# A change to a kernel

A Trainium2 kernel in Tile for eight cores. Each change is traced through the code before it is run; then its result is given, and at the end why.

## The inputs

From the reference program:

~~~python
D_MODEL = 1024
BATCH = 1
SEQ = 256
DEPTH = 2
N_MIXERS = 2
A_HEADS = 8
A_HEAD_DIM = D_MODEL // A_HEADS
MOBA_BLOCK = 256
MOBA_TOPK = 3
MOBA_QCHUNK = 64
R_HEADS = 4
R_QK_DIM = D_MODEL // R_HEADS
R_V_DIM = 2 * D_MODEL // R_HEADS
R_CHUNK = 128
D_FF = 4 * D_MODEL
ROPE_THETA = 10000.0
EPS = 1e-6
NEG = -1e30
N_A = (DEPTH + 1) // 2
N_R = DEPTH // 2
kernel_name = "moba_retention_hybrid_trunk"
_drawn_inputs = setup_float32
def setup_float32(seed: int = 0) -> dict:
    key = jax.random.key(0)
    ks = jax.random.split(key, 12)
    f32 = jnp.float32
    D = D_MODEL
    return {
        "x": jax.random.normal(ks[0], (BATCH, SEQ, D), f32),
        "norm_mix_g": 1.0 + 0.05 * jax.random.normal(ks[1], (DEPTH, D), f32),
        "norm_mlp_g": 1.0 + 0.05 * jax.random.normal(ks[2], (DEPTH, D), f32),
        "a_w_qkv": jax.random.normal(ks[3], (N_A, D, 3 * D), f32) * D ** -0.5,
        "a_q_gain": 1.0 + 0.05 * jax.random.normal(ks[4], (N_A, A_HEAD_DIM), f32),
        "a_k_gain": 1.0 + 0.05 * jax.random.normal(ks[5], (N_A, A_HEAD_DIM), f32),
        "a_w_o": jax.random.normal(ks[6], (N_A, D, D), f32) * D ** -0.5,
        "r_w_in": jax.random.normal(ks[7], (N_R, D, 6 * D), f32) * D ** -0.5,
        "r_w_out": jax.random.normal(ks[8], (N_R, 2 * D, D), f32) * (2 * D) ** -0.5,
        "mlp_w1": jax.random.normal(ks[9], (DEPTH, D, D_FF), f32) * D ** -0.5,
        "mlp_w2": jax.random.normal(ks[10], (DEPTH, D_FF, D), f32) * D_FF ** -0.5,
    }
def setup_float32(seed=0):
    import zlib
    import numpy as np
    out = dict(_drawn_inputs(seed))
    spreads = {}
    factors = {'a_q_gain': 4.726, 'a_k_gain': 4.112}
    for name, (base, spread) in spreads.items():
        noise = np.random.default_rng([zlib.crc32(name.encode()), seed]).standard_normal(out[name].shape)
        drawn = base * np.exp(spread * noise) if base else spread * noise
        out[name] = __import__('jax').numpy.asarray(drawn.astype(out[name].dtype))
    for name, factor in factors.items():
        out[name] = (out[name] * factor).astype(out[name].dtype)
    return out
def setup_inputs():
    return {k: jnp.asarray(v).astype(jnp.bfloat16) for k, v in setup_float32(0).items()}
~~~

## The kernel

This version passes the check below.

~~~python
import numpy as np
import ml_dtypes
import concourse.bass as bass
from concourse.libnrt import PhysicalAddress
from concourse.replica_groups import get_dma_mask_from_physical, get_hbm_peer, logical_to_physical_core_id
from concourse import mybir
F32 = mybir.dt.float32
BF = mybir.dt.bfloat16
ALU = mybir.AluOpType
ACT = mybir.ActivationFunctionType
AX = mybir.AxisListType
P = 128
C8 = ("core_a", "core_b", "hbm")
EPS = 1e-6
THETA = 10000.0
def input_shard_spec():
    return {
        "norm_mlp_g": (None, C8),
        "a_w_o": (None, None, C8),
        "r_w_out": (None, C8, None),
        "mlp_w1": (None, None, C8),
        "mlp_w2": (None, C8, None),
    }
def _tables():
    pos = np.arange(256, dtype=np.float64)
    inv = THETA ** (-np.arange(64, dtype=np.float64) / 64)
    ang = (pos[:, None] * inv[None, :]).reshape(2, P, 64).transpose(1, 0, 2)
    rope_a = np.stack([np.cos(ang), np.sin(ang)], 2)
    inv = THETA ** (-np.arange(128, dtype=np.float64) / 128)
    ang = inv[:, None] * pos[None, :]
    rope_r = np.stack([np.cos(ang), np.sin(ang)], 1)
    s = np.arange(P)[:, None]
    t = np.arange(256)[None, :]
    dec = []
    for core in range(8):
        lg = np.log1p(-(2.0 ** (-5.0 - core // 2)))
        d = np.where(t >= s, np.exp(lg * np.maximum(t - s, 0)), 0.0) / 16.0
        dec.append(d)
    dec = np.concatenate(dec, 0)
    f = lambda a: np.ascontiguousarray(a, dtype=np.float32)
    return f(rope_a), f(rope_r), f(dec)
def kernel(tc, ins, outs):
    nc = tc.nc
    out = outs[0]
    V, S, G, T, SP = nc.vector, nc.scalar, nc.gpsimd, nc.tensor, nc.sync
    rope_a_np, rope_r_np, dec_np = _tables()
    d_rope_a = nc.inline_tensor(rope_a_np, name="rope_a")
    d_rope_r = nc.inline_tensor(rope_r_np, name="rope_r")
    d_dec = nc.inline_tensor(dec_np, name="decay")
    ET = mybir.EngineType
    TT = (0, 1)
    with (
        tc.sbuf_pool(name="sb", bufs=1) as sb,
        tc.psum_pool(name="ps", bufs=1) as ps,
        tc.manual_schedule(engines={ET.PE, ET.DVE, ET.Activation, ET.Pool, ET.SP}),
    ):
        def tile(shape, dt, name):
            return sb.tile(shape, dt, name=name)
        _n = [0]
        def psum(shape, dt=F32):
            _n[0] += 1
            return ps.tile(shape, dt, name=f"ps{_n[0]}", tag="b", bufs=7)
        xt = [tile([P, 1024], BF, f"xt{t}") for t in TT]
        gin = tile([8, P], BF, "gin")
        grow = tile([P, 256], BF, "grow")
        gow = tile([4, P], BF, "gow")
        wqkv = tile([P, 3, 8, P], BF, "wqkv")
        rope_a = [tile([P, 2, 64], F32, f"rope_a{t}") for t in TT]
        x0 = tile([P, 2, P], BF, "x0")
        wo = tile([P, 8, P], BF, "wo")
        w1 = [tile([P, 8, 512], BF, f"w1_{i}") for i in range(2)]
        w2 = [tile([P, 4, 1024], BF, f"w2_{i}") for i in range(2)]
        win = tile([P, 8, 768], BF, "win")
        wout = tile([P, 2, 1024], BF, "wout")
        rope_r = tile([P, 2, 256], F32, "rope_r")
        dec = tile([P, 256], F32, "dec")
        V.memset(grow[:], 0.0)
        load = SP.dma_start
        S.dma_start(out=xt[0][:], in_=ins["x"][0, 0:P, :])
        S.dma_start(out=gin[:], in_=ins["norm_mix_g"][0].rearrange("(k c) -> k c", c=P))
        S.dma_start(out=grow[0:1, P:256], in_=ins["a_k_gain"][0:1, :])
        S.preload_act_table_set("natural_log_exp_and_others")
        G.dma_start(out=rope_a[0][:], in_=d_rope_a[:, 0, :, :])
        G.dma_start(out=grow[0:1, 0:P], in_=ins["a_q_gain"][0:1, :])
        pid = SP.partition_id()
        ident_t = tile([P, P], BF, "ident")
        G.memset(ident_t[:], 0.0)
        G.affine_select(ident_t[:], ident_t[:], [[-1, P]], ALU.not_equal, 1.0, base=0, channel_multiplier=1)
        def load_w(j):
            load(
                out=wqkv[:, j],
                in_=ins["a_w_qkv"][0, :, bass.ds(pid * P + j * 1024, P)].rearrange("(k p) c -> p k c", p=P),
            )
        load_w(1)
        load_w(0)
        load(out=rope_a[1][:], in_=d_rope_a[:, 1, :, :])
        load(out=xt[1][:], in_=ins["x"][0, P : 2 * P, :])
        load_w(2)
        wz = tile([P, 512], BF, "wz")
        V.memset(wz[:], 0.0)
        pwarm = ps.tile([P, 512], F32, name="pwarm", tag="d", bufs=1)
        def warm(n, cols=512):
            for _ in range(n):
                T.matmul(pwarm[:, 0:cols], lhsT=wz[:, 0:P], rhs=wz[:, 0:cols], start=True, stop=True)
        mhalf1 = tile([P, 1], F32, "mhalf1")
        V.memset(mhalf1[:], -0.5)
        eps_c = tile([P, 1], F32, "eps_c")
        V.memset(eps_c[:], EPS)
        lnd_c = tile([P, 1], F32, "lnd_c")
        V.memset(lnd_c[:], float(-0.5 * np.log(128.0)))
        ones_c = tile([P, 1], BF, "ones_c")
        V.memset(ones_c[:], 1.0)
        one_r = tile([P, 2, P], BF, "one_r")
        V.memset(one_r[:, 0, :], 1.0)
        V.memset(one_r[:, 1, :], -1.0)
        V.memset(gow[:], 0.0)
        ones_b = tile([P, P], BF, "ones_b")
        G.memset(ones_b[:], 1.0)
        one8 = tile([P, 8], F32, "one8")
        V.memset(one8[:], 1.0)
        mask_t = tile([P, P], BF, "maskb")
        id32 = tile([P, P], F32, "id32")
        G.memset(mask_t[:], 0.0)
        G.affine_select(mask_t[:], mask_t[:], [[-1, P]], ALU.is_ge, -1e30, base=0, channel_multiplier=1)
        G.tensor_copy(id32[:], ident_t[:])
        ident, maskb = ident_t[:], mask_t[:]
        SYNC = mybir.DependencyInfo(mybir.DependencyClass.Sync, mybir.DependencyReason.DATA)
        def after(point, items):
            for dst, src in items:
                i = load(out=dst, in_=src)
                if point is not None:
                    tc.add_manual_dep(i.ins, point.ins.name, SYNC, reason="release")
        def chunks(dst, src, step):
            return [(dst[:, a : a + step], src[:, a : a + step]) for a in range(0, dst.shape[1], step)]
        L_w1 = [chunks(w1[i], ins["mlp_w1"][i].rearrange("(k p) f -> p k f", p=P), 1) for i in range(2)]
        def halves(dst, src):
            return [
                (dst[:, k, h * 512 : (h + 1) * 512], src[:, k, h * 512 : (h + 1) * 512])
                for k in range(dst.shape[1])
                for h in range(2)
            ]
        L_w2 = [halves(w2[i], ins["mlp_w2"][i].rearrange("(k p) f -> p k f", p=P)) for i in range(2)]
        wi = ins["r_w_in"][0]
        L_win = []
        mine_off = (pid % 2) * 1024 + (pid // 2) * 256
        for j, off in enumerate([mine_off, pid * 256 + 2048, pid * 256 + 4096]):
            L_win.append(
                [
                    (
                        win[:, k : k + 2, j * 256 : (j + 1) * 256],
                        wi[k * P : (k + 2) * P, bass.ds(off, 256)].rearrange("(k p) c -> p k c", p=P),
                    )
                    for k in (0, 2, 4, 6)
                ]
            )
        L_rope = [(rope_r[:], d_rope_r[:, :, :])]
        L_dec = [(dec[:], d_dec[bass.ds(pid * P, P), :])]
        L_wout = halves(wout, ins["r_w_out"][0].rearrange("(k p) f -> p k f", p=P))
        L_wo = chunks(wo, ins["a_w_o"][0].rearrange("(k p) c -> p k c", p=P), 4)
        L_gow = [
            (gow[0:2, :], ins["norm_mlp_g"][:, :]),
            (gow[2:3, :], ins["norm_mix_g"][1:2, bass.ds(pid * P, P)]),
            (x0[:], ins["x"][0, :, bass.ds(pid * P, P)].rearrange("(t p) c -> p t c", p=P)),
        ]
        after(None, L_gow + L_wo + L_w1[0][0:6])
        og = [tile([P, 8, P], BF, f"og{t}") for t in TT]
        xg = [[tile([P, 8, P], BF, f"xg{i}{t}") for t in TT] for i in range(3)]
        rg = [[tile([P, 8, P], BF, f"rg{i}{t}") for t in TT] for i in range(3)]
        sg = [[tile([P, 8], F32, f"sg{i}{t}") for t in TT] for i in range(3)]
        yg = [tile([P, 8], F32, f"yg{t}") for t in TT]
        fg = [tile([P, 8, P], BF, "fg0")]
        rh = [tile([P, 8, 64], BF, f"rh{h}") for h in range(2)]
        fh = [tile([P, 8, 64], BF, f"fh{h}") for h in range(2)]
        xo = tile([P, 2, 64], F32, "xo")
        rg[2].pop()
        qk = [tile([P, 2, 2, P], BF, f"qk{t}") for t in TT]
        recv = og + sum(xg, []) + sum(rg, []) + sum(sg, []) + yg + fg[0:1] + rh + qk + fh + [xo]
        with tc.collective(
            replica_groups=[list(range(8))], shared_outs=[b[:] for b in recv], sems=len(recv) + 3
        ) as cc:
            sem = {id(b): cc.sems[i] for i, b in enumerate(recv)}
            def gather(dst, src):
                pat = "R p f -> S p R f" if len(dst.shape) == 3 else "R p f -> S p (R f)"
                n = cc.remote_dma_broadcast_einops(dst[:], src, remote_sem=sem[id(dst)], repeat=pat)
                cc.wait_inc(sem[id(dst)], n, acquire=[dst[:]])
            def a2a(dst, src):
                n = cc.remote_dma_broadcast_einops(
                    dst[:], src, remote_sem=sem[id(dst)], rearrange="R p S f -> S p R f"
                )
                cc.wait_inc(sem[id(dst)], n, acquire=[dst[:]])
            def pair_exchange(t, src):
                m, done = sem[id(qk[t])], cc.sems[len(recv) + t]
                for arm in tc.SwitchCoreId([ET.Pool], n=128):
                    peer = get_hbm_peer(arm.pa)
                    dst = qk[t][:, arm.logical % 2]
                    cc.remote_dma_fused(
                        [
                            bass.RemoteDMATransfer(
                                dma_engine_mask=peer.peer_dma_mask,
                                src=src,
                                dsts=[
                                    bass.Dst(dst, rid=arm.pa.rid, pnc=arm.pa.pnc, write_sem=m.sem),
                                    bass.Dst(dst, rid=peer.peer_routing_id, pnc=peer.peer_pid, write_sem=m.sem),
                                ],
                            )
                        ],
                        local_sem=done,
                    )
                cc.wait_inc(m, 2 * 16, acquire=[qk[t][:]])
                cc.wait_inc(done, 16, acquire_for_writing=[src])
            def spread(src):
                m, done = sem[id(xo)], cc.sems[len(recv) + 2]
                for arm in tc.SwitchCoreId([ET.Pool], n=512):
                    rank = arm.logical % 8
                    chip = [
                        PhysicalAddress.from_phys(
                            logical_to_physical_core_id(arm.logical - rank + r, arm.node_id_4), node_id=arm.node_id_4
                        )
                        for r in range(8)
                    ]
                    masks = [[get_dma_mask_from_physical(a.phys, b.phys) for b in chip] for a in chip]
                    for c in range(2):
                        r = 2 * (rank % 4) + c
                        cc.remote_dma(
                            xo[:, rank // 4], src[:, 64 * c : 64 * c + 64], remote_sem=m,
                            pid=chip[r].pnc, routing_id=chip[r].rid, dma_engine_mask=masks[rank][r], local_sem=done,
                        )
                    sent = sum(bin(masks[rank][2 * (rank % 4) + c]).count("1") for c in range(2))
                    got = sum(bin(masks[o][rank]).count("1") for o in (rank // 2, 4 + rank // 2))
                    cc.wait_inc(m, got, acquire=[xo[:]])
                    cc.wait_inc(done, sent, acquire_for_writing=[src])
            gb = tile([P, 2, 2, P], F32, "gb")
            ctab = tile([P, 2, 2, P], F32, "ctab")
            stab = tile([P, 2, 2, P], F32, "stab")
            def gain_rows():
                pg = psum([P, 2, 2, P])
                g2 = grow[:].rearrange("p (j c) -> p j c", j=2)
                T.matmul(pg[:, :, 0, :], lhsT=one_r[:, 0, :], rhs=g2, start=True, stop=True)
                T.matmul(pg[:, :, 1, 0:64], lhsT=one_r[:, 1, :], rhs=g2[:, :, 64:128], start=True, stop=True)
                T.matmul(pg[:, :, 1, 64:128], lhsT=one_r[:, 0, :], rhs=g2[:, :, 0:64], start=True, stop=True)
                for j in (1, 0):
                    S.copy(gb[:, j], pg[:, j])
            def rope_table(E, t, j, v):
                tab = (ctab, stab)[v][:, j, t].rearrange("p (h c) -> p h c", h=2)
                E.tensor_tensor(
                    tab,
                    rope_a[t][:, v].unsqueeze(1).broadcast_to([P, 2, 64]),
                    gb[:, j, v].rearrange("p (h c) -> p h c", h=2),
                    ALU.mult,
                )
            g0T = tile([P, 8], F32, "g0T")
            hT = [tile([P, 8, P], BF, f"hT{t}") for t in TT]
            msx = [tile([P, 1], F32, f"msx{t}") for t in TT]
            rsx = [tile([P, 1], F32, f"rsx{t}") for t in TT]
            epx = [tile([P, 1], F32, f"epx{t}") for t in TT]
            def gain0():
                pg = psum([P, 8], BF)
                T.transpose(pg[:], gin[:], ident[0:8, 0:8])
                V.tensor_copy(g0T[:], pg[:])
            def xT_mm(t, nv):
                pa = psum([P, nv, P], BF)
                pb = psum([P, 8 - nv, P], BF)
                for k in range(8):
                    T.transpose(pa[:, k, :] if k < nv else pb[:, k - nv, :], xt[t][:, k * P : (k + 1) * P], ident)
                return pa, pb
            def xT_copy(t, nv, pa, pb):
                V.tensor_tensor(
                    hT[t][:, 0:nv, :], pa[:], g0T[:, 0:nv].unsqueeze(2).broadcast_to([P, nv, P]), ALU.mult
                )
                for k in range(nv, 8):
                    S.activation(hT[t][:, k, :], pb[:, k - nv, :], ACT.Copy, scale=g0T[:, k : k + 1])
            junk = [tile([P, 1024], BF, f"junk{t}") for t in TT]
            mhalf = tile([P, 2], F32, "mhalf")
            def xstat0():
                S.activation(junk[0][:], xt[0][:], ACT.Square, scale=1.0 / 32.0, accum_out=msx[0][:])
            def xstat1(h):
                c = slice(h * 512, (h + 1) * 512)
                if h == 0:
                    S.activation(
                        junk[1][:, c], xt[1][:, c], ACT.Square, scale=1.0 / 32.0, accum_out=mhalf[:, 0:1]
                    )
                else:
                    V.scalar_tensor_tensor(
                        junk[1][:, c], xt[1][:, c], 1.0 / 1024.0, xt[1][:, c], ALU.mult, ALU.mult,
                        accum_out=mhalf[:, 1:2],
                    )
            def xsum1():
                G.tensor_tensor(msx[1][:], mhalf[:, 0:1], mhalf[:, 1:2], ALU.add)
            def xeps(t):
                G.tensor_scalar(epx[t][:], msx[t][:], EPS, EPS, ALU.add, ALU.mult)
            def xrstd(t):
                S.activation(rsx[t][:], msx[t][:], ACT.Ln, bias=eps_c[:])
                S.activation(rsx[t][:], rsx[t][:], ACT.Exp, scale=-0.5)
            qT = [tile([P, P], BF, f"qT{t}") for t in TT]
            kT = [tile([P, P], BF, f"kT{t}") for t in TT]
            vv = [tile([P, P], BF, f"vv{t}") for t in TT]
            def qkv_mm(t, j):
                u = psum([P, P])
                for k in range(8):
                    T.matmul(u[:], lhsT=hT[t][:, k, :], rhs=wqkv[:, j, k], start=k == 0, stop=k == 7)
                return u
            def sumsq(u, t, j):
                nm = f"{t}{j}"
                ms = tile([P, 1], F32, "msq" + nm)
                jk = tile([P, P], BF, "jkq" + nm)
                S.activation(jk[:], u[:], ACT.Square, scale=P ** -0.5, accum_out=ms[:])
                return ms
            def fac_ln(ms, t):
                S.activation(ms[:], ms[:], ACT.Ln, bias=epx[t][:])
            def fac_exp(ms, t, j):
                f = tile([P, 1], F32, f"fqk{t}{j}")
                S.activation(f[:], ms[:], ACT.Exp, scale=-0.5, bias=lnd_c[:] if j == 0 else 0.0)
                return f
            ra = [[tile([P, P], F32, f"ra{t}{j}") for j in range(2)] for t in TT]
            rb = [[tile([P, P], F32, f"rb{t}{j}") for j in range(2)] for t in TT]
            rr = [[tile([P, P], BF, f"rr{t}{j}") for j in range(2)] for t in TT]
            def rope_mul(u, t, j, part):
                a, b, M = ra[t][j], rb[t][j], ALU.mult
                if part == 0:
                    V.tensor_tensor(a[:], u[:], ctab[:, j, t], M)
                else:
                    V.tensor_tensor(b[:, 0:64], u[:, 64:128], stab[:, j, t, 0:64], M)
                    V.tensor_tensor(b[:, 64:128], u[:, 0:64], stab[:, j, t, 64:128], M)
            def rope_add(t, j):
                dst = rr[t][0] if j == 0 else ra[t][1]
                V.tensor_tensor(dst[:], ra[t][j][:], rb[t][j][:], ALU.add)
            def rope(u, t, j):
                rope_mul(u, t, j, 0)
                rope_mul(u, t, j, 1)
                rope_add(t, j)
            def k_scale(t, f):
                S.activation(rr[t][1][:], ra[t][1][:], ACT.Copy, scale=f[:])
            def to_T(src):
                pt = psum([P, P], BF)
                T.transpose(pt[:], src[:], ident)
                return pt
            def v_scale(t, u):
                S.activation(vv[t][:], u[:], ACT.Copy, scale=rsx[t][:])
            def scores(t):
                n = (t + 1) * P
                pS = psum([P, n])
                for s in range(t + 1):
                    T.matmul(pS[:, s * P : (s + 1) * P], lhsT=qT[t][:], rhs=kT[s][:], start=True, stop=s < t)
                T.matmul(pS[:, t * P : n], lhsT=ident, rhs=maskb, start=False, stop=True)
                return pS
            def row_max(t, pS, fq):
                nm = tile([P, 1], F32, f"nm{t}")
                V.reduce_max(nm[:], pS[:], axis=AX.X, negate=True)
                V.tensor_tensor(nm[:], nm[:], fq[:], ALU.mult)
                return nm
            def exps(t, pS, nm, fq):
                pr = tile([P, (t + 1) * P], BF, f"pr{t}")
                sm = tile([P, 1], F32, f"sm{t}")
                S.activation(pr[:], pS[:], ACT.Exp, bias=nm[:], scale=fq[:], accum_out=sm[:])
                return pr, sm
            def norm_p(t, pr, sm):
                V.reciprocal(sm[:], sm[:])
                V.tensor_scalar(pr[:], pr[:], sm[:], None, ALU.mult)
            def probs_T(t, pr):
                pt = psum([P, t + 1, P], BF)
                for s in range(t + 1):
                    T.transpose(pt[:, s, :], pr[:, s * P : (s + 1) * P], ident)
                return pt
            def probs_copy(t, pt):
                pT = tile([P, t + 1, P], BF, f"pT{t}")
                V.tensor_copy(pT[:], pt[:])
                return pT
            def attn_out(t, pT):
                po = psum([P, P])
                for s in range(t + 1):
                    T.matmul(po[:], lhsT=vv[s][:], rhs=pT[:, s, :], start=s == 0, stop=s == t)
                ob = tile([P, P], BF, f"ob{t}")
                i = V.tensor_copy(ob[:], po[:])
                gather(og[t], ob[:])
                return i
            gT = tile([P, 4], F32, "gT")
            xres = [[tile([P, P], F32, f"xr{i}{t}") for t in TT] for i in range(4)]
            xgo = [[tile([P, P], F32, f"xgo{i}{t}") for t in TT] for i in range(3)]
            def gcol(i):
                j = (0, 2, 1)[i]
                return gT[:, j : j + 1]
            def residual_mm():
                pg = psum([P, 4], BF)
                T.transpose(pg[:], gow[:], ident[0:4, 0:4])
                S.copy(gT[:], pg[:])
                px = psum([P, 2, P], BF)
                for t in TT:
                    T.transpose(px[:, t, :], x0[:, t, :], ident)
                return px
            def residual_copy(t, px):
                S.copy(xres[0][t][:], px[:, t, :])
                G.tensor_scalar(xgo[0][t][:], xres[0][t][:], gcol(0), None, ALU.mult)
            rs1 = [tile([P, 1], F32, f"rs1{t}") for t in TT]
            epy = [tile([P, 1], F32, f"epy{t}") for t in TT]
            rs2 = [[tile([P, 1], F32, f"rq{i}{t}") for t in TT] for i in range(3)]
            ss_ = {}
            def advance(i, t, pacc, between=None, defer=False):
                xs = tile([P, P], BF, f"xs{i}{t}")
                p = V.scalar_tensor_tensor(xs[:], pacc, gcol(i), xgo[i][t][:], ALU.mult, ALU.add)
                gather(xg[i][t], xs[:])
                if between:
                    between()
                def rest():
                    V.tensor_tensor(xres[i + 1][t][:], pacc, xres[i][t][:], ALU.add)
                    sq = tile([P, P], BF, f"sq{i}{t}")
                    S.activation(sq[:], xres[i + 1][t][:], ACT.Square, scale=1.0 / 32.0)
                    ss_[i, t] = sq
                if defer:
                    return p, rest
                rest()
                return p
            def send_stat(i, t):
                pss = psum([P, 1])
                T.matmul(pss[:], lhsT=ss_[i, t][:], rhs=ones_c[:], start=True, stop=True)
                ss = tile([P, 1], F32, f"ss{i}{t}")
                p = V.tensor_copy(ss[:], pss[:])
                gather(sg[i][t], ss[:])
                if i < 2:
                    V.tensor_scalar(xgo[i + 1][t][:], xres[i + 1][t][:], gcol(i + 1), None, ALU.mult)
                return p
            def stat(i, t):
                jk = tile([P, 8], F32, f"jst{i}{t}")
                ms = tile([P, 1], F32, f"mst{i}{t}")
                V.scalar_tensor_tensor(jk[:], sg[i][t][:], EPS / 8.0, one8[:], ALU.add, ALU.mult, accum_out=ms[:])
                V.reciprocal(rs2[i][t][:], ms[:])
                if i == 1:
                    V.tensor_scalar(rs1[t][:], ms[:], 4.0, None, ALU.mult)
                    G.tensor_tensor(rs1[t][:], rs1[t][:], mhalf1[:], ALU.pow)
                    V.tensor_scalar(epy[t][:], ms[:], EPS, None, ALU.mult)
            def wo_mm(t):
                pa = psum([P, P])
                for h in range(8):
                    T.matmul(pa[:], lhsT=wo[:, h, :], rhs=og[t][:, h, :], start=h == 0, stop=h == 7)
                return pa[:]
            def partial_mm(i, t, wk, lhs, scale, between=None, at=4, dve=(1, 3)):
                nk = len(lhs)
                pb = tile([P, 8, P], BF, f"pb{i}{t}")
                py = [psum([P, 2, P]) for _ in range(4)]
                for k0 in range(0, nk, 2):
                    for n in range(4):
                        if between and 2 * k0 + n == at:
                            between()
                        for k in range(k0, min(k0 + 2, nk)):
                            T.matmul(
                                py[n][:], lhsT=lhs[k], rhs=wk[:, k, n * 256 : (n + 1) * 256],
                                start=k == 0, stop=k == nk - 1,
                            )
                for n in range(4):
                    dst = pb[:, n * 2 : (n + 1) * 2, :]
                    if n not in dve:
                        S.activation(dst, py[n][:], ACT.Copy, scale=scale)
                    elif isinstance(scale, float):
                        p = V.tensor_copy(dst, py[n][:])
                    else:
                        p = V.tensor_scalar(dst, py[n][:], scale, None, ALU.mult)
                a2a(rg[i][t], pb[:])
                return p
            def partial_halves(wk, lhs, scale):
                py = [[psum([P, 4, 64]) for _ in range(2)] for _ in range(2)]
                for k0 in (0, 2):
                    for h in range(2):
                        for g in range(2):
                            for k in (k0, k0 + 1):
                                w = wk[:, k, 512 * h : 512 * h + 512].rearrange("p (s c) -> p s c", s=8)
                                T.matmul(
                                    py[h][g][:], lhsT=lhs[k],
                                    rhs=w[:, 4 * g : 4 * g + 4, :],
                                    start=k == 0, stop=k == 3,
                                )
                for h in range(2):
                    pb = tile([P, 8, 64], BF, f"pbh{h}")
                    S.activation(pb[:, 0:4, :], py[h][0][:], ACT.Copy, scale=scale)
                    p = V.tensor_scalar(pb[:, 4:8, :], py[h][1][:], scale, None, ALU.mult)
                    a2a(rh[h], pb[:])
                return p
            def reduce_T(i, t):
                pr_ = psum([P, P])
                order = (0, 1, 4, 5, 6, 7, 2, 3)
                for r in order:
                    w = dF[t][:, r // 2, :] if i == 1 else ident
                    T.matmul(pr_[:], lhsT=rg[i][t][:, r, :], rhs=w, start=r == 0, stop=r == 3)
                return pr_[:]
            def up_mm(l, i, t, h, between=None):
                pu = psum([P, 2, P])
                for m in range(2):
                    if m == 1 and between:
                        between()
                    c = (2 * h + m) * P
                    for u in range(2):
                        for k in range(8):
                            T.matmul(
                                pu[:, m, 64 * u : 64 * u + 64], lhsT=w1[l][:, k, c : c + P],
                                rhs=xg[i][t][:, k, 64 * u : 64 * u + 64], start=k == 0, stop=k == 7,
                            )
                return pu
            def up_act(l, t, h, pu):
                r = tile([P, 2, P], BF, f"r{l}{t}{h}")
                a = tile([P, 2, P], BF, f"a{l}{t}{h}")
                S.activation(r[:], pu[:], ACT.Relu)
                V.tensor_tensor(a[:], r[:], r[:], ALU.mult)
                return [a[:, 0, :], a[:, 1, :]]
            def mlp_up_h(l, i, t, h, between=None):
                return up_act(l, t, h, up_mm(l, i, t, h, between))
            def mlp_up(l, i, t):
                return mlp_up_h(l, i, t, 0) + mlp_up_h(l, i, t, 1)
            vr = [tile([P, 256], BF, f"vr{t}") for t in TT]
            def ret_mine(t, between=None, before_rope=None, mid_rope=None):
                tok = slice(t * P, (t + 1) * P)
                A = tile([P, 2, P], F32, f"rrA{t}")
                B = tile([P, 2, P], F32, f"rrB{t}")
                mk = tile([P, 2, P], BF, f"mk{t}")
                pq = [psum([P, P]) for _ in range(2)]
                cos, sin = rope_r[:, 0, tok], rope_r[:, 1, tok]
                for h in range(2):
                    if h == 1 and between:
                        between()
                    for k in range(8):
                        T.matmul(
                            pq[h][:], lhsT=win[:, k, h * P : (h + 1) * P], rhs=xg[1][t][:, k, :],
                            start=k == 0, stop=k == 7,
                        )
                    if h == 0 and before_rope:
                        before_rope()
                    V.tensor_tensor(A[:, h, :], pq[h][:], cos, ALU.mult)
                    if h == 0:
                        V.tensor_tensor(B[:, 1, :], pq[0][:], sin, ALU.mult)
                        if mid_rope:
                            mid_rope()
                    else:
                        V.scalar_tensor_tensor(B[:, 0, :], pq[1][:], -1.0, sin, ALU.mult, ALU.mult)
                V.tensor_tensor(mk[:], A[:], B[:], ALU.add)
                pair_exchange(t, mk[:])
            def ret_v(t, between=None, at=4):
                pv = psum([P, 256])
                for k in range(8):
                    if k == at and between:
                        between()
                    T.matmul(pv[:], lhsT=xg[1][t][:, k, :], rhs=win[:, k, 256:512], start=k == 0, stop=k == 7)
                S.copy(vr[t][:], pv[:])
            RS = [tile([P, P], F32, f"RS{t}") for t in TT]
            dF = [tile([P, 4, P], BF, f"dF{t}") for t in TT]
            def ret_rs(t):
                dg = tile([P, P], BF, f"dg{t}")
                S.activation(dg[:], ident, ACT.Copy, scale=rs1[t][:])
                return dg
            def ret_rs_bc(t, dg):
                pr_ = psum([P, P])
                T.matmul(pr_[:], lhsT=ones_b[:], rhs=dg[:], start=True, stop=True)
                S.copy(RS[t][:], pr_[:])
            def ret_g_mm(t):
                pg = psum([P, 2, P])
                for m in range(2):
                    for k in range(8):
                        T.matmul(
                            pg[:, m, :], lhsT=win[:, k, 512 + m * P : 512 + (m + 1) * P], rhs=xg[1][t][:, k, :],
                            start=k == 0, stop=k == 7,
                        )
                return pg
            def ret_tanh(t, pg):
                th = tile([P, 2, P], F32, f"th{t}")
                gs = tile([P, 2, P], F32, f"gs{t}")
                V.tensor_tensor(gs[:], pg[:], RS[t][:].unsqueeze(1).broadcast_to([P, 2, P]), ALU.mult)
                S.activation(th[:], gs[:], ACT.Tanh)
                return gs, th
            def ret_silu(t, gs, th):
                V.scalar_tensor_tensor(gs[:], th[:], 1.0, gs[:], ALU.add, ALU.mult)
                return gs
            PTs = {}
            def ret_S(t):
                for s in range(t + 1):
                    pS = psum([P, P])
                    for h in range(2):
                        T.matmul(pS[:], lhsT=qk[s][:, 1, h, :], rhs=qk[t][:, 0, h, :], start=h == 0, stop=h == 1)
                    b = tile([P, P], BF, f"PT{t}{s}")
                    d = dec[:, (t - s) * P : (t - s + 1) * P]
                    V.scalar_tensor_tensor(b[:], pS[:], rs2[1][s][:], d, ALU.mult, ALU.mult)
                    PTs[t, s] = b
            def ret_Y(t):
                py = psum([P, 2, P])
                for e in range(2):
                    for s in range(t + 1):
                        T.matmul(
                            py[:, e, :], lhsT=vr[s][:, e * P : (e + 1) * P], rhs=PTs[t, s][:],
                            start=s == 0, stop=s == t,
                        )
                return py
            def ret_ysq(t, py):
                sq = tile([P, 2, P], BF, f"ysq{t}")
                return sq, S.activation(sq[:], py[:], ACT.Square, scale=512 ** -0.5)
            def ret_ystat(t, sq):
                ss = tile([P, 1], F32, f"yss{t}")
                pss = psum([P, 1])
                for e in range(2):
                    T.matmul(pss[:], lhsT=sq[:, e, :], rhs=ones_c[:], start=e == 0, stop=e == 1)
                V.tensor_copy(ss[:], pss[:])
                gather(yg[t], ss[:])
            def ret_z(t, py, gs):
                z = tile([P, 2, P], BF, f"z{t}")
                V.tensor_tensor(z[:], py[:], gs[:], ALU.mult)
                return [z[:, 0, :], z[:, 1, :]]
            def ret_F(t):
                ms = tile([P, 4], F32, f"msy{t}")
                F_ = tile([P, 4], F32, f"F{t}")
                y2 = yg[t][:].rearrange("p (h c) -> p h c", c=2)
                V.scalar_tensor_tensor(ms[:], y2[:, :, 0], epy[t][:], y2[:, :, 1], ALU.add, ALU.add)
                G.tensor_tensor(F_[:], ms[:], mhalf1[:].broadcast_to([P, 4]), ALU.pow)
                return F_
            def ret_dF(t, F_):
                for h in range(4):
                    if h < 2:
                        S.activation(dF[t][:, h, :], ident, ACT.Copy, scale=F_[:, h : h + 1])
                    else:
                        V.tensor_scalar(dF[t][:, h, :], ident, F_[:, h : h + 1], None, ALU.mult)
            xtok = [tile([P, P], F32, f"xtok{t}") for t in TT]
            def final_prep(t):
                px = psum([P, P])
                T.transpose(px[:], xres[3][t][:], id32[:])
                S.copy(xtok[t][:], px[:])
            def final(t):
                pr_ = psum([P, P])
                for r in range(8):
                    T.matmul(pr_[:], lhsT=ident, rhs=rg[2][t][:, r, :], start=r == 0, stop=r == 7)
                fb = tile([P, P], BF, f"fb{t}")
                V.tensor_tensor(fb[:], pr_[:], xtok[t][:], ALU.add)
                gather(fg[t], fb[:])
            def final_half(h):
                pr_ = psum([P, 64])
                for r in range(8):
                    T.matmul(pr_[:], lhsT=ident, rhs=rh[h][:, r, :], start=r == 0, stop=r == 7)
                fb = tile([P, 64], BF, f"fbh{h}")
                V.tensor_tensor(fb[:], pr_[:], xo[:, h, :], ALU.add)
                gather(fh[h], fb[:])
            def store(t, point):
                i = SP.dma_start(
                    out=out[0, t * P : (t + 1) * P, :].rearrange("p (r f) -> p r f", r=8), in_=fg[t][:]
                )
                if point is not None:
                    tc.add_manual_dep(i.ins, point.ins.name, SYNC, reason="release")
            def store_half(h):
                SP.dma_start(
                    out=out[0, P : 2 * P, 512 * h : 512 * h + 512].rearrange("p (r f) -> p r f", r=8), in_=fh[h][:]
                )
            warm(5)
            gain0()
            xstat0()
            xT_copy(0, 6, *xT_mm(0, 6))
            xeps(0)
            gain_rows()
            rope_table(G, 0, 1, 0)
            rope_table(V, 0, 1, 1)
            rope_table(G, 0, 0, 0)
            rope_table(G, 0, 0, 1)
            warm(1)
            k0 = qkv_mm(0, 1)
            ms = sumsq(k0, 0, 1)
            rope(k0, 0, 1)
            fac_ln(ms, 0)
            f = fac_exp(ms, 0, 1)
            xrstd(0)
            k_scale(0, f)
            for j in (1, 0):
                for v in range(2):
                    rope_table(G, 1, j, v)
            warm(2)
            q0 = qkv_mm(0, 0)
            rope(q0, 0, 0)
            ms = sumsq(q0, 0, 0)
            px1 = xT_mm(1, 7)
            ktp = to_T(rr[0][1])
            S.copy(kT[0][:], ktp[:])
            fac_ln(ms, 0)
            qtp = to_T(rr[0][0])
            S.copy(qT[0][:], qtp[:])
            fq0 = fac_exp(ms, 0, 0)
            xT_copy(1, 7, *px1)
            xstat1(0)
            warm(1)
            pS0 = scores(0)
            nm0 = row_max(0, pS0, fq0)
            k1 = qkv_mm(1, 1)
            xstat1(1)
            p0 = exps(0, pS0, nm0, fq0)
            v0 = qkv_mm(0, 2)
            ms1 = sumsq(k1, 1, 1)
            xsum1()
            xeps(1)
            v_scale(0, v0)
            q1 = qkv_mm(1, 0)
            norm_p(0, *p0)
            mq1 = sumsq(q1, 1, 0)
            fac_ln(ms1, 1)
            f = fac_exp(ms1, 1, 1)
            rope_mul(k1, 1, 1, 0)
            rope_mul(k1, 1, 1, 1)
            pt0 = probs_T(0, p0[0])
            pT0 = probs_copy(0, pt0)
            v1 = qkv_mm(1, 2)
            rope_add(1, 1)
            k_scale(1, f)
            xrstd(1)
            rope_mul(q1, 1, 0, 0)
            after(attn_out(0, pT0), L_w1[0][6:8] + L_w2[0][0:3])
            rope_mul(q1, 1, 0, 1)
            rope_add(1, 0)
            warm(2)
            ktp = to_T(rr[1][1])
            S.copy(kT[1][:], ktp[:])
            warm(1)
            qtp = to_T(rr[1][0])
            S.copy(qT[1][:], qtp[:])
            fac_ln(mq1, 1)
            px = residual_mm()
            residual_copy(0, px)
            fq1 = fac_exp(mq1, 1, 0)
            residual_copy(1, px)
            v_scale(1, v1)
            pS1 = scores(1)
            nm1 = row_max(1, pS1, fq1)
            p1 = exps(1, pS1, nm1, fq1)
            after(advance(0, 0, wo_mm(0), lambda: norm_p(1, *p1)), L_w2[0][3:7])
            S.preload_act_table_set("exp_and_others")
            warm(4)
            pt1 = probs_T(1, p1[0])
            pT1 = probs_copy(1, pt1)
            after(attn_out(1, pT1), L_w2[0][7:8] + L_win[0] + L_win[2][0:1])
            a0 = mlp_up_h(0, 0, 0, 0)
            send_stat(0, 0)
            a0 = a0 + mlp_up_h(0, 0, 0, 1)
            def wo1():
                after(advance(0, 1, wo_mm(1)), L_rope + L_win[2][1:2])
            wo1()
            stat(0, 0)
            p = partial_mm(0, 0, w2[0], a0, rs2[0][0][:])
            send_stat(0, 1)
            after(p, L_win[2][2:4] + L_win[1])
            a1 = mlp_up(0, 0, 1)
            advance(1, 0, reduce_T(0, 0))
            stat(0, 1)
            after(
                partial_mm(
                    0, 1, w2[0], a1, rs2[0][1][:], lambda: after(send_stat(1, 0), L_dec + L_wout[0:1])
                ),
                L_wout[1:4],
            )
            stat(1, 0)
            ret_mine(0)
            dg = ret_rs(0)
            g0 = ret_g_mm(0)
            ret_rs_bc(0, dg)
            g0 = ret_tanh(0, g0)
            after(advance(1, 1, reduce_T(0, 1)), L_w1[1][0:3])
            gs0 = ret_silu(0, *g0)
            ret_v(0, lambda: ret_S(0), 6)
            send_stat(1, 1)
            sq0, i = ret_ysq(0, ret_Y(0))
            after(i, L_w1[1][3:7])
            z0 = ret_z(0, ret_Y(0), gs0)
            fb_ = []
            ret_mine(1, None, lambda: (ret_ystat(0, sq0), stat(1, 1)), lambda: fb_.append(ret_F(0)))
            dg = ret_rs(1)
            after(partial_mm(1, 0, wout, z0, 1.0, dve=(1,)), L_w1[1][7:8] + L_w2[1][0:4])
            ret_dF(0, fb_[0])
            g1 = ret_g_mm(1)
            ret_rs_bc(1, dg)
            g1 = ret_tanh(1, g1)
            ret_v(1, lambda: ret_S(1), 3)
            gs1 = ret_silu(1, *g1)
            p, rest = advance(2, 0, reduce_T(1, 0), defer=True)
            after(p, L_w2[1][4:5])
            z1 = ret_z(1, ret_Y(1), gs1)
            sq1, i = ret_ysq(1, ret_Y(1))
            after(i, L_w2[1][5:8])
            warm(1)
            rest()
            partial_mm(1, 1, wout, z1, 1.0, lambda: ret_ystat(1, sq1), 1)
            F1 = ret_F(1)
            i = mlp_up_h(1, 2, 0, 0)
            pu = up_mm(1, 2, 0, 1, lambda: send_stat(2, 0))
            ret_dF(1, F1)
            i = i + up_act(1, 0, 1, pu)
            stat(2, 0)
            partial_mm(2, 0, w2[1], i, rs2[2][0][:], lambda: advance(2, 1, reduce_T(1, 1)), 0)
            final_prep(0)
            final_prep(1)
            send_stat(2, 1)
            i = mlp_up(1, 2, 1)
            spread(xtok[1][:])
            stat(2, 1)
            p = partial_halves(w2[1], i, rs2[2][1][:])
            final(0)
            store(0, p)
            final_half(0)
            final_half(1)
            for h in range(2):
                store_half(h)
~~~

## The check

Each version is built for the chip and then run in the instruction-level simulator with its race detector on. The run must end, and the outputs must be finite and agree with the reference within bounds. A version can fail by a data race, a semaphore race, a deadlock, NaN or inf, wrong values, a read of memory that it has not written, or a refusal by the build. The simulator fills memory that was never written with NaN and refuses most reads of bytes that still belong to an earlier tile. Tile gives a tile its slot at its first write; tiles of one tag take their slots in the order in which the code first writes them, while other ready work may be reordered; a deadlock over slots is found when the kernel is built.

## Change 1, to the kernel above

~~~diff
--- before.py
+++ after.py
@@ -163,8 +163,9 @@
             (x0[:], ins["x"][0, :, bass.ds(pid * P, P)].rearrange("(t p) c -> p t c", p=P)),
         ]
         after(None, L_gow + L_wo + L_w1[0][0:6])
-        og = [tile([P, 8, P], BF, f"og{t}") for t in TT]
-        xg = [[tile([P, 8, P], BF, f"xg{i}{t}") for t in TT] for i in range(3)]
+        og = [tile([P, 2, 8, 64], BF, f"og{t}") for t in TT]
+        xg = [[tile([P, 2, 8, 64], BF, f"xg{i}{t}") for t in TT] for i in range(3)]
+        U2 = [slice(0, 64), slice(64, 128)]
         rg = [[tile([P, 8, P], BF, f"rg{i}{t}") for t in TT] for i in range(3)]
         sg = [[tile([P, 8], F32, f"sg{i}{t}") for t in TT] for i in range(3)]
         yg = [tile([P, 8], F32, f"yg{t}") for t in TT]
@@ -176,13 +177,18 @@
         qk = [tile([P, 2, 2, P], BF, f"qk{t}") for t in TT]
         recv = og + sum(xg, []) + sum(rg, []) + sum(sg, []) + yg + fg[0:1] + rh + qk + fh + [xo]
         with tc.collective(
-            replica_groups=[list(range(8))], shared_outs=[b[:] for b in recv], sems=len(recv) + 3
+            replica_groups=[list(range(8))], shared_outs=[b[:] for b in recv], sems=len(recv) + 3 + 8
         ) as cc:
             sem = {id(b): cc.sems[i] for i, b in enumerate(recv)}
             def gather(dst, src):
                 pat = "R p f -> S p R f" if len(dst.shape) == 3 else "R p f -> S p (R f)"
                 n = cc.remote_dma_broadcast_einops(dst[:], src, remote_sem=sem[id(dst)], repeat=pat)
                 cc.wait_inc(sem[id(dst)], n, acquire=[dst[:]])
+            sem_u = {id(b): cc.sems[len(recv) + 3 + i] for i, b in enumerate(og + sum(xg, []))}
+            def gather_u(dst, u, src):
+                m = (sem if u == 0 else sem_u)[id(dst)]
+                n = cc.remote_dma_broadcast_einops(dst[:, u], src, remote_sem=m, repeat="R p f -> S p R f")
+                cc.wait_inc(m, n, acquire=[dst[:, u]])
             def a2a(dst, src):
                 n = cc.remote_dma_broadcast_einops(
                     dst[:], src, remote_sem=sem[id(dst)], rearrange="R p S f -> S p R f"
@@ -366,12 +372,14 @@
                 V.tensor_copy(pT[:], pt[:])
                 return pT
             def attn_out(t, pT):
-                po = psum([P, P])
-                for s in range(t + 1):
-                    T.matmul(po[:], lhsT=vv[s][:], rhs=pT[:, s, :], start=s == 0, stop=s == t)
-                ob = tile([P, P], BF, f"ob{t}")
-                i = V.tensor_copy(ob[:], po[:])
-                gather(og[t], ob[:])
+                po = [psum([P, 64]) for _ in U2]
+                for u, c in enumerate(U2):
+                    for s in range(t + 1):
+                        T.matmul(po[u][:], lhsT=vv[s][:], rhs=pT[:, s, c], start=s == 0, stop=s == t)
+                for u in range(2):
+                    ob = tile([P, 64], BF, f"ob{t}{u}")
+                    i = V.tensor_copy(ob[:], po[u][:])
+                    gather_u(og[t], u, ob[:])
                 return i
             gT = tile([P, 4], F32, "gT")
             xres = [[tile([P, P], F32, f"xr{i}{t}") for t in TT] for i in range(4)]
@@ -395,13 +403,15 @@
             rs2 = [[tile([P, 1], F32, f"rq{i}{t}") for t in TT] for i in range(3)]
             ss_ = {}
             def advance(i, t, pacc, between=None, defer=False):
-                xs = tile([P, P], BF, f"xs{i}{t}")
-                p = V.scalar_tensor_tensor(xs[:], pacc, gcol(i), xgo[i][t][:], ALU.mult, ALU.add)
-                gather(xg[i][t], xs[:])
+                for u, c in enumerate(U2):
+                    xs = tile([P, 64], BF, f"xs{i}{t}{u}")
+                    p = V.scalar_tensor_tensor(xs[:], pacc[u], gcol(i), xgo[i][t][:, c], ALU.mult, ALU.add)
+                    gather_u(xg[i][t], u, xs[:])
                 if between:
                     between()
                 def rest():
-                    V.tensor_tensor(xres[i + 1][t][:], pacc, xres[i][t][:], ALU.add)
+                    for u, c in enumerate(U2):
+                        V.tensor_tensor(xres[i + 1][t][:, c], pacc[u], xres[i][t][:, c], ALU.add)
                     sq = tile([P, P], BF, f"sq{i}{t}")
                     S.activation(sq[:], xres[i + 1][t][:], ACT.Square, scale=1.0 / 32.0)
                     ss_[i, t] = sq
@@ -428,10 +438,11 @@
                     G.tensor_tensor(rs1[t][:], rs1[t][:], mhalf1[:], ALU.pow)
                     V.tensor_scalar(epy[t][:], ms[:], EPS, None, ALU.mult)
             def wo_mm(t):
-                pa = psum([P, P])
-                for h in range(8):
-                    T.matmul(pa[:], lhsT=wo[:, h, :], rhs=og[t][:, h, :], start=h == 0, stop=h == 7)
-                return pa[:]
+                pa = [psum([P, 64]) for _ in U2]
+                for u in range(2):
+                    for h in range(8):
+                        T.matmul(pa[u][:], lhsT=wo[:, h, :], rhs=og[t][:, u, h, :], start=h == 0, stop=h == 7)
+                return [a[:] for a in pa]
             def partial_mm(i, t, wk, lhs, scale, between=None, at=4, dve=(1, 3)):
                 nk = len(lhs)
                 pb = tile([P, 8, P], BF, f"pb{i}{t}")
@@ -474,25 +485,38 @@
                     a2a(rh[h], pb[:])
                 return p
             def reduce_T(i, t):
-                pr_ = psum([P, P])
+                pr_ = [psum([P, 64]) for _ in U2]
                 order = (0, 1, 4, 5, 6, 7, 2, 3)
-                for r in order:
-                    w = dF[t][:, r // 2, :] if i == 1 else ident
-                    T.matmul(pr_[:], lhsT=rg[i][t][:, r, :], rhs=w, start=r == 0, stop=r == 3)
-                return pr_[:]
+                for u, c in enumerate(U2):
+                    for r in order:
+                        w = dF[t][:, r // 2, c] if i == 1 else ident[:, c]
+                        T.matmul(pr_[u][:], lhsT=rg[i][t][:, r, :], rhs=w, start=r == 0, stop=r == 3)
+                return [a[:] for a in pr_]
             def up_mm(l, i, t, h, between=None):
                 pu = psum([P, 2, P])
                 for m in range(2):
                     if m == 1 and between:
                         between()
                     c = (2 * h + m) * P
-                    for u in range(2):
+                    for u, cu in enumerate(U2):
                         for k in range(8):
                             T.matmul(
-                                pu[:, m, 64 * u : 64 * u + 64], lhsT=w1[l][:, k, c : c + P],
-                                rhs=xg[i][t][:, k, 64 * u : 64 * u + 64], start=k == 0, stop=k == 7,
+                                pu[:, m, cu], lhsT=w1[l][:, k, c : c + P], rhs=xg[i][t][:, u, k, :],
+                                start=k == 0, stop=k == 7,
                             )
                 return pu
+            def mlp_up_u(l, i, t, between=None):
+                pu = [psum([P, 2, P]) for _ in range(2)]
+                for u, cu in enumerate(U2):
+                    if u == 1 and between:
+                        between()
+                    for m in range(4):
+                        for k in range(8):
+                            T.matmul(
+                                pu[m // 2][:, m % 2, cu], lhsT=w1[l][:, k, m * P : (m + 1) * P],
+                                rhs=xg[i][t][:, u, k, :], start=k == 0, stop=k == 7,
+                            )
+                return up_act(l, t, 0, pu[0]) + up_act(l, t, 1, pu[1])
             def up_act(l, t, h, pu):
                 r = tile([P, 2, P], BF, f"r{l}{t}{h}")
                 a = tile([P, 2, P], BF, f"a{l}{t}{h}")
@@ -514,11 +538,12 @@
                 for h in range(2):
                     if h == 1 and between:
                         between()
-                    for k in range(8):
-                        T.matmul(
-                            pq[h][:], lhsT=win[:, k, h * P : (h + 1) * P], rhs=xg[1][t][:, k, :],
-                            start=k == 0, stop=k == 7,
-                        )
+                    for u, cu in enumerate(U2):
+                        for k in range(8):
+                            T.matmul(
+                                pq[h][:, cu], lhsT=win[:, k, h * P : (h + 1) * P], rhs=xg[1][t][:, u, k, :],
+                                start=k == 0, stop=k == 7,
+                            )
                     if h == 0 and before_rope:
                         before_rope()
                     V.tensor_tensor(A[:, h, :], pq[h][:], cos, ALU.mult)
@@ -535,7 +560,7 @@
                 for k in range(8):
                     if k == at and between:
                         between()
-                    T.matmul(pv[:], lhsT=xg[1][t][:, k, :], rhs=win[:, k, 256:512], start=k == 0, stop=k == 7)
+                    T.matmul(pv[:], lhsT=xg[1][t][:, :, k, :], rhs=win[:, k, 256:512], start=k == 0, stop=k == 7)
                 S.copy(vr[t][:], pv[:])
             RS = [tile([P, P], F32, f"RS{t}") for t in TT]
             dF = [tile([P, 4, P], BF, f"dF{t}") for t in TT]
@@ -552,7 +577,7 @@
                 for m in range(2):
                     for k in range(8):
                         T.matmul(
-                            pg[:, m, :], lhsT=win[:, k, 512 + m * P : 512 + (m + 1) * P], rhs=xg[1][t][:, k, :],
+                            pg[:, m, :], lhsT=win[:, k, 512 + m * P : 512 + (m + 1) * P], rhs=xg[1][t][:, :, k, :],
                             start=k == 0, stop=k == 7,
                         )
                 return pg
@@ -723,9 +748,7 @@
             pt1 = probs_T(1, p1[0])
             pT1 = probs_copy(1, pt1)
             after(attn_out(1, pT1), L_w2[0][7:8] + L_win[0] + L_win[2][0:1])
-            a0 = mlp_up_h(0, 0, 0, 0)
-            send_stat(0, 0)
-            a0 = a0 + mlp_up_h(0, 0, 0, 1)
+            a0 = mlp_up_u(0, 0, 0, lambda: send_stat(0, 0))
             def wo1():
                 after(advance(0, 1, wo_mm(1)), L_rope + L_win[2][1:2])
             wo1()
@@ -733,7 +756,7 @@
             p = partial_mm(0, 0, w2[0], a0, rs2[0][0][:])
             send_stat(0, 1)
             after(p, L_win[2][2:4] + L_win[1])
-            a1 = mlp_up(0, 0, 1)
+            a1 = mlp_up_u(0, 0, 1)
             advance(1, 0, reduce_T(0, 0))
             stat(0, 1)
             after(
~~~

### Trace

1. The hunks in order:
 - `og` and `xg` become `[P, 2, 8, 64]`, and `U2` holds two column slices.
 - `sems` grows by 8, with new `sem_u` and `gather_u`.
 - `attn_out` uses two `[P, 64]` PSUM tiles, and its sends are named `ob{t}{u}`.
 - `advance` takes a list `pacc` and sends `xs{i}{t}{u}`.
 - `wo_mm` and `reduce_T` return two tiles each.
 - `up_mm` indexes `xg[i][t][:, u, k, :]`.
 - New `mlp_up_u` holds two `[P, 2, P]` tiles.
 - `ret_mine` splits its groups by `cu`. `ret_v` and `ret_g_mm` take `xg[1][t][:, :, k, :]`.
 - Two call sites use `mlp_up_u`; `send_stat(0, 0)` moves into its `between`.

2. Semaphore indices. `recv` holds og 2, xg 6, rg 5 (one popped), sg 6, yg 2, fg 1, rh 2, qk 2, fh 2, xo 1: 29 in total. The pair exchange takes 29 and 30, `spread` takes 31, and `sem_u` takes 32 to 39 for 2 + 6 tiles. `len(recv) + 3 + 8` is 40, so the last index fits. Each half is sent once: u=0 on `sem`, u=1 on `sem_u`. Can one half's wait be met by the other half's increments? No, because the two halves never share a semaphore. The Trainium skill counts 256 hardware semaphores per core, of which some are reserved, and 40 is inside that.

3. Landing bytes. `dst[:, u]` is `[P, 8, 64]`, bytes 0 to 1023 for u=0 and 1024 to 2047 for u=1 of each partition. The pattern `"R p f -> S p R f"` puts core R's 64 columns at row R, the shape that `fh` receives too. Could a peer's u=1 write overlap a PE read of u=0? The byte ranges are disjoint, and readers of u=1 follow `acquire=[dst[:, u]]` for u=1. No earlier reader exists, since each tile is received once. That closes.

4. Who reads `og` and `xg` under the new layout. `wo_mm` reads `og[t][:, u, h, :]`, `[P, 64]`, into `pa[u]`, `[P, 64]`. `up_mm` and `mlp_up_u` read `[:, u, k, :]` into 64 columns. `ret_mine` does the same into `pq[h][:, cu]`. `ret_v` and `ret_g_mm` read `[:, :, k, :]`, `[P, 2, 64]`, whose traversal is tokens 0..63 then 64..127. No old three-index use remains. `gather` with its shape test now serves only sg, yg, fg and fh.

5. Values. In `reduce_T`, `rhs=ident[:, c]` gives out[i, j] = rg[c_j, r, i] summed over r, the transpose's column half. `dF[t][:, r // 2, c]` is the scaled diagonal's same half. The order 0,1,4,5,6,7,2,3 starts at r=0 and stops at r=3, once per u. In `attn_out`, `pT[:, s, c]` selects queries. `advance` pairs `pacc[u]` with `xgo[i][t][:, c]`, and `rest()` fills both halves of `xres` before `Square`. All six `advance` calls receive a list.

6. PSUM groups. In `mlp_up_u`, bank `pu[0]` sees u=0 m=0, u=0 m=1, later u=1 m=0, u=1 m=1, each with k=0..7 finished before the next group. Does a `start=True` on u=1 ruin u=0? The skill's PSUM page says that flag clears bits over the bank, not data, and the earlier groups add nothing further. `between` writes `pss` in its own bank. In `ret_mine`, both `cu` groups of `pq[h]` finish before the vector read in program order. Sizes are 2*128*4 = 1 KiB or less, inside one bank.

7. Slots of tag `b`, seven. Numbering first writes from `pS0`=0: k1=1, v0=2, q1=3, pt0=4, v1=5, po=6,7, ktp=8, qtp=9, pg=10, px=11, pS1=12. Under strict rotation, po[1]=7 needs pS0, read by `exps(0)` earlier; pg=10 needs q1, whose last `rope_mul` precedes; pS1=12 needs v1, and `v_scale(1, v1)` stands just before `scores(1)`. Next: pa=13,14; pt1=15; po=16,17; pu=18,19, where 19 needs pS1, read by `exps`; pss=20 needs pa[0]=13, whose second reader ran in the undeferred `rest()`. No cycle here.

8. Middle: wo_mm(1)=21,22; py=23..26 need 16..19, and `up_act` has read 18 and 19; pss=27; pu=28,29; reduce_T=30,31; py=32..35 need 25..28, and pss=36 needs 29, also read. The retention stretch: pq=37,38; g=39; broadcast=40; reduce_T=41,42; pv=43; S=44; pss=45; Y=46,47; pq=48, pss=49, pq=50; py=51..54; g1=55; bc=56; pv=57; S=58,59.

9. The deferred case: `reduce_T(1, 0)` takes 60 and 61, held until `rest()`. Between come Y=62,63 only; `warm` uses tag `d`. Then py[0]=64, pss=65, py=66, 67, 68; 67 and 68 need 60 and 61, and `rest()` precedes. Last: 69, 70, pss=71, `reduce_T(1, 1)`=72,73 written before py since `at` is 0, py=74..77, prep=78,79, pss=80, 81, 82, halves=83..86 needing 76..79, all read earlier. No wait points backwards.

10. Order of work and engines. The vector operations have one PSUM input (`pacc[u]`) and one SBUF tensor. `ob` and `xs` copies are distinct names and never rewritten, so a send in flight keeps its source. `mlp_up_u` defines its call to `up_act` earlier in text, but is called after it exists. `send_stat(0, 0)` needs `ss_[0, 0]`, set by `advance(0, 0)`. In `attn_out` and `advance`, `after` still receives the vector instruction of the last half, and no producer of that instruction awaits the loads it releases.

11. New operand form: `lhsT=xg[1][t][:, :, k, :]`, a stationary operand of 2 runs of 64 with element step 512. Is it refused? The skill's SBUF page gives operands step/count pairs beyond dim 0, within a 16-bit step, so 512 fits, and 2*64 = 128 columns match `pv`'s partitions. The builder already takes `partial_mm`'s `[P, 2, 128]` output against a flat 256-column `rhs`, so moving shapes go by count. Its rule for a two-run `lhsT` is not printed, which stays a remainder.

12. Weighing: no race, shared count, slot cycle or wrong index was found. The riskiest new access is the early PE read of `xg[...][:, 0]` while half 1 arrives; `gather_u`'s separate semaphore and `acquire=[dst[:, u]]` close it. The two-run stationary operand is the remaining build risk. The forecast is that it passes.

Verdict before the run: it passes the check (chance of passing: 82 in 100).

### Result

The version was refused by the build.

~~~text
AssertionError: matmul: the stationary operand (lhsT) lowers to [[1024, 128], [512, 2], [1, 64]], which must be a [K, M] pattern with exactly one free dimension (got 3 dims including the partition dim); slice or rearrange lhsT so its free dims merge (the compiler back end: "RHS AP can only have one free dimension")
~~~

## Trying a fix

The message refuses a stationary operand with two free dimensions, the case step 11 left open. In `[P, 2, 8, 64]` a row holds 1024 elements, and `xg[1][t][:, :, k, :]` takes 2 halves 512 apart with 64 elements each: `[[1024, 128], [512, 2], [1, 64]]`. The gap keeps them from merging. The change set this off in `ret_v`. `ret_g_mm` has the same slice as moving operand and was traced earlier, so it was accepted; no other `lhsT` reads `xg`. One repair is to give `ret_v` 128 adjacent token columns per k. A local copy into `[P, 8, P]` does so and leaves the half sends, their semaphores and the early readers alone. Returning `xg` to the old layout would instead make every landing half strided.

~~~diff
--- before.py
+++ after.py
@@ -557,9 +557,12 @@
                 pair_exchange(t, mk[:])
             def ret_v(t, between=None, at=4):
+                xv = tile([P, 8, P], BF, f"xv{t}")
+                for u, cu in enumerate(U2):
+                    V.tensor_copy(xv[:, :, cu], xg[1][t][:, u])
                 pv = psum([P, 256])
                 for k in range(8):
                     if k == at and between:
                         between()
-                    T.matmul(pv[:], lhsT=xg[1][t][:, :, k, :], rhs=win[:, k, 256:512], start=k == 0, stop=k == 7)
+                    T.matmul(pv[:], lhsT=xv[:, k, :], rhs=win[:, k, 256:512], start=k == 0, stop=k == 7)
                 S.copy(vr[t][:], pv[:])
             RS = [tile([P, P], F32, f"RS{t}") for t in TT]
~~~

`xv[:, k, :]` has one free run of 128, with tokens in the old order, so `pv` keeps its values. The vector copies need both halves of `xg[1][t]`, which `ret_mine(t)` has already required before its own vector work, so no new cross-core wait arises. Two tiles add 4 KiB per partition and no PSUM slot. The remaining risk is a later race or slot fault that the refusal hid; none is visible in the code order. Chance of passing: 87 in 100.

The patched version passed the check.

The pass confirms that a local copy with adjacent columns cures the fault, and that `ret_g_mm` may keep its two-run moving operand. The patched version was not run on a chip. The half sends and the early readers stay; what it gives up is that `ret_v` no longer reads `xg[1][t]` directly, so its matmuls also wait for two vector copies. Two matmuls per `k`, one for each token half, are another place to mend, untried.

## Why change 1 failed

The deciding rule is the one that the build asserts: outside `perf_mode=DoubleRow`, the free dims of a stationary operand must merge into one. With their inner step of 1, these two dims would merge only if the outer step equalled the length of the inner run, here 64, and the halves of one chunk lie 8·64 elements apart.

Before the change these lines were protected by the `[P, 8, P]` layout, in which `xg[1][t][:, k, :]` was a single run of `P` elements.

On a chip. The build refuses this version, so no program exists and nothing reaches a chip.

The trace in hindsight. Step 11 picked the right operand, "a stationary operand of 2 runs of 64 with element step 512", then let it through. It rested on the general step/count form of operands, a 16-bit step and the count 2·64 = 128. None of these says what a weight load accepts.

Its comparison did not bear on the question. In `partial_mm` the `[P, 2, 128]` output is a whole contiguous tile that merges to one run of 256, and the flat 256-column operand is `rhs`, the moving one.

The printed code gave a warning. Every `lhsT` in the passing kernel, such as `hT[t][:, k, :]` and `rg[i][t][:, r, :]`, has a single free dim, while slices that do not merge, such as `g2[:, :, 64:128]`, occur as `rhs`. The Trainium skill's tensor engine page also speaks of a single column step for the weights, but only among the conditions of its fast weight load, so it is a hint and no more.

Step 12 kept this as a remaining build risk but ranked the gather's ordering above it. Step 4 checked only the traversal in `ret_v`, not the operand's role. The semaphore and slot counts of steps 2 and 7 to 9 hold on recount, and the patched version, which adds neither a semaphore nor a PSUM slot, passes with them.

To carry over. When a re-laid-out buffer is also read as `lhsT`, write out that slice's lowered step/count list and check that, outside `perf_mode=DoubleRow`, its free dims merge into one. A multi-run slice accepted as a moving operand or an output is no evidence for the stationary one.
